# A change to a kernel

A Trainium2 kernel in raw Bass. Each change is traced through the code before it is run; then its result is given, and at the end why.

## The inputs

From the reference program:

~~~python
D_MODEL = 1024
BATCH = 1
SEQ = 256
DEPTH = 2
GRID_W = 64
CTX_LEN = 256
EPS = 1e-6
A_WIDTH = 512
A_CONV = 3
B_HEADS = 4
B_DK = 128
B_DV = 128
B_CONV = 3
B_CHUNK = 64
B_QK = B_HEADS * B_DK
B_VW = B_HEADS * B_DV
IN_EVEN = 3 * A_WIDTH + 2 * B_QK + 2 * B_VW + 4 * B_HEADS
MIX_EVEN = A_WIDTH + B_VW
C_HEADS = 8
C_Q_LORA = 384
C_KV_LORA = 256
C_NOPE = 128
C_ROPE = 64
C_VDIM = 128
C_QBLOCK = 128
IN_ODD = C_Q_LORA + C_KV_LORA + C_ROPE
MIX_ODD = C_HEADS * C_VDIM
ROPE_BASE = 10000.0
P_HEADS = 8
P_NKEYS = 128
P_NEXP = P_NKEYS * P_NKEYS
P_DKEY = 128
P_TOPK = 16
P_BLOCK = 128
N_EVEN = (DEPTH + 1) // 2
N_ODD = DEPTH // 2
kernel_name = 'hybrid_conv_deltanet_mla_peer_dit'
~~~

The reference program's inputs, by name, type and shape:

~~~text
x: float32 [1, 256, 1024]
c: float32 [1, 1024]
ctx: float32 [1, 256, 1024]
c_ctx: float32 [1024]
w_mod: float32 [2, 1024, 6144]
b_mod: float32 [2, 6144]
norm1: float32 [2, 1024]
norm2: float32 [2, 1024]
ev_w_in: float32 [1, 1024, 3600]
ev_a_conv: float32 [1, 3, 512]
ev_qkv_conv: float32 [1, 3, 1536]
ev_a_log: float32 [1, 2, 4]
ev_dt_bias: float32 [1, 2, 4]
ev_o_norm: float32 [1, 128]
ev_w_out: float32 [1, 1024, 1024]
od_w_in: float32 [1, 1024, 704]
od_q_norm: float32 [1, 384]
od_kv_norm: float32 [1, 256]
od_w_uq: float32 [1, 384, 1536]
od_w_ukv: float32 [1, 256, 2048]
od_w_out: float32 [1, 1024, 1024]
p_w_q: float32 [2, 1024, 1024]
p_keys: float32 [2, 8, 2, 128, 64]
p_u: float32 [2, 16384, 1024]
p_v: float32 [2, 16384, 1024]
norm_f: float32 [1024]
~~~

## The kernel

This version passes the check below. Parts that the changes do not touch are left out, as marked.

~~~python
from contextlib import ExitStack
import numpy as np
import concourse.bass as bass
from concourse import mybir
F32 = mybir.dt.float32
U32 = mybir.dt.uint32
ALU = mybir.AluOpType
ACT = mybir.ActivationFunctionType
AX = mybir.AxisListType.X
P = 128
D = 1024
KT = D // P
NTOK = 4
# ... lines 14 to 20 left out
PH = 8
NKEY = 128
TOPK = 16
# ... lines 24 to 38 left out
        self.sem = sem
        self.events = list(events)
        self.at = {e: i + 1 for i, e in enumerate(self.events)}
        assert len(self.at) == len(self.events)
        self.done = 0
    def count(self, event):
        return self.at[event]
    def mark(self, ins, event):
        assert self.events[self.done] == event, (self.events[self.done], event)
        self.done += 1
        ins.then_inc(self.sem, 1)
class Steps:
    def __init__(self, eng, sem):
        self.eng, self.sem, self.n = eng, sem, 0
# ... lines 53 to 70 left out
    for _ in range(n):
        yield
SECOND_CHUNK = 8
def both_chunks(chunk, s):
# ... lines 75 to 77 left out
    both = together(chunk(2 * s), later(2 * s + 1))
# ... lines 79 to 90 left out
    for i, _ in enumerate(y for y in main if y is not PART):
        for _ in range(2):
# ... lines 93 to 129 left out
    tiles = (2 * s, 2 * s + 1)
# ... lines 131 to 156 left out
        g += [("ht", "p0", t, h) for t in tiles for h in range(2)]
# ... lines 158 to 175 left out
def early_groups(g):
    g.append(("mcol",))
    for t in EARLY_TILES:
        g += [("ht", "m1", t, h) for h in range(2)] + [("lkv", t)] + ([("lq", t)] if t >= 2 else [])
# ... lines 180 to 182 left out
    for s in range(PART_STAGES):
        scores, outputs, turns = part_stage(s)
        if scores is not None:
            g += [("sc", 2 * scores + i) for i in range(2)]
        if outputs is not None:
            g.append(("o", outputs))
        if turns is not None:
            g += [("pT", 2 * turns + i) for i in range(2)]
def attention_groups(g):
# ... lines 192 to 203 stand in the diff
    g += [("ht", "p1", 3, h) for h in range(2)]
    for j in range(4):
        g += pair(3, j)
def group_names():
    first = [("ht", "m0", t, h) for t in (0, 1) for h in range(2)]
# ... lines 209 to 223 left out
    for _ in stages:
        pass
def w_in_loads():
    last = {3: ("pq", 0, 1), 4: ("pq", 0, 3), 5: ("pq", 0, 5), 1: ("ga", 0, 3), 2: ("ga", 0, 3),
            0: ("bg", 0, 1), 6: ("z", 1)}
# ... lines 229 to 242 left out
def build(nc, T, out):
    with ExitStack() as ctx:
        def sb(name, shape, dt=F32):
            return ctx.enter_context(nc.sbuf_tensor(name, shape, dt))
        def sem(name):
            return ctx.enter_context(nc.semaphore(name))
# ... lines 249 to 255 left out
        straight = sb("straight", [P, D])
        score_left = sb("score_left", [P, 2 * NKEY])
        cand = sb("cand", [P, TOPK * TOPK])
        cand_left = sb("cand_left", [P, TOPK * TOPK])
        onehot = sb("onehot", [P, 2, TOPK, TOPK])
        iota16 = sb("iota16", [P, TOPK])
        top_val = sb("top_val", [P, 2, TOPK])
        top_idx = sb("top_idx", [P, 2, TOPK], U32)
        best = sb("best", [P, TOPK])
        best_pos = sb("best_pos", [P, TOPK], U32)
        pos_ab = sb("pos_ab", [P, 2, TOPK], U32)
        sel_ab = sb("sel_ab", [P, 2, TOPK])
        gate_stat = sb("gate_stat", [P, 3])
        gate_exp = sb("gate_exp", [P, TOPK])
        expert_cur = sb("expert_cur", [P, 2, TOPK], U32)
        gate_cur = sb("gate_cur", [P, 2, TOPK])
# ... lines 272 to 275 left out
        ps = ctx.enter_context(nc.psum_tensor("ps", [P, 8, 512], F32))
# ... lines 277 to 281 left out
        def rows_of(i):
            return slice(i * HALF, (i + 1) * HALF)
# ... lines 284 to 296 left out
        STREAM = 12288
        hbuf0 = [area(16384, 2, D), area(10240, 2, D, of=wring)]
        def mixer_memory(s):
# ... lines 300 to 308 left out
            shift = STREAM * s
# ... lines 310 to 333 left out
        S = area(27648, 2, 512)
# ... lines 335 to 342 left out
        w_q1 = [wring[:, 8192:10240], area(16384, 2048), wring[:, 0:4096]]
# ... lines 344 to 347 left out
        hT1 = by_tokens(straight[:, :])
# ... lines 349 to 365 left out
        oT = {2: by_tokens(area(4096, D)), 3: by_tokens(area(10240, D, of=wring))}
# ... lines 367 to 369 left out
        shift_p1, scale_p1 = consts[:, P:P + D], wring[:, 11264:12288]
        keys1 = area(21504, PH, P)
        score1 = {2: area(22528, PH, 256), 3: area(18432, PH, 256)}
        hx2_1 = {2: area(27648, D), 3: area(20480, D)}
        qT1 = {(t, j): by_tokens(area(24576 + 1024 * (t - 2) + 256 * j, 256)) for t in (2, 3) for j in range(4)}
        qT1[2, 0] = by_tokens(consts[:, P + D:P + D + 256])
        qT1[2, 1] = by_tokens(consts[:, P + D + 256:P + D + 512])
        peer_gate1 = area(5120, D, of=wring)
        gain_f = area(4096, D, of=wring)
        final = [area(21504, D), area(22528, D)]
# ... lines 380 to 382 left out
        rstd = small[:, 104:128]
# ... lines 384 to 419 left out
        product = Order(sem("product_done"), GROUPS)
# ... lines 421 to 435 left out
        bc_landed = {n: sem("landed_" + "_".join(map(str, n))) for n in bc_names}
# ... lines 437 to 441 left out
        ssq_ready = Order(sem("ssq_ready"), norm_events)
        h_ready = Order(sem("h_ready"), norm_events)
# ... lines 444 to 476 left out
        x_ready = Order(sem("x_ready"), [("m0", t) for t in range(NTOK)] + [("p0", t) for t in range(NTOK)]
                        + [("m1", t) for t in (2, 3)] + [("p1", t) for t in (2, 3)])
# ... lines 479 to 481 left out
        late_names = ["kv1", "ukv", "q_1", "uq_n", "uq_r", "uq_n3", "uq_r3", "ukv_3", "out1_0", "out1_1", "q1_0", "q1_1", "q1_2"]
# ... lines 483 to 489 left out
        stored = sem("stored")
        slot_landed = [sem(f"slot_landed{k}") for k in range(RING)]
        slot_free = sem("slot_free")
        dots_ready = sem("dots_ready")
# ... lines 494 to 499 stand in the diff
        peer_straight = sem("peer_straight_halves_copied")
        gated = Order(sem("gated_sum_ready"), [(0, 0), (0, 1), (0, 2), (1, 2)])
        N_EARLY, N_SECOND_EARLY = GROUPS.index(("mcol",)), GROUPS.index(("ht", "m1", 2, 0))
        N_ATTENTION = GROUPS.index(("st", 0))
        N_LATE = GROUPS.index(("sc", HC))
# ... lines 505 to 523 left out
        def out_bank(pe, name):
            bank, before = place_of[name]
            if before:
                pe.wait_ge(bank_free[bank], before)
            return ps[:, bank, :]
        def in_bank(eng, name):
            eng.wait_ge(product.sem, product.count(name))
            return ps[:, bank_of(name), :]
        def free_bank(ins, name):
            ins.then_inc(bank_free[bank_of(name)], 1)
        def taken(eng, name):
            bank, before = place_of[name]
            eng.wait_ge(bank_free[bank], before + 1)
        def sum_banks_taken(pe, count, banks=range(NBANK_SUMS, NBANK)):
# ... lines 538 to 542 left out
        for name, last, slot in LOADS:
# ... lines 544 to 552 left out
        def load_weight(sp, name, src):
            slot, _, before = load_at[name]
            if before is not None and before[0] == "mod":
                sp.wait_ge(mod_done, MODS.index(before[1:]) + 1)
# ... lines 557 to 562 left out
        def load_half(sp, i):
            c, half = half_at[i]
# ... lines 565 to 604 left out
        def per_head(col):
            return col.unsqueeze(2).broadcast_to((P, HB, P))
# ... lines 607 to 614 left out
        def norm_act(act, stage, t, dst, first):
            e = ssq_ready.count((stage, t)) - 1
            act.wait_ge(*first)
            act_step(nc.scalar.activation(dst, x[:, t, :], ACT.Square, accum_out=ssq[:, e:e + 1]))
            ssq_ready.mark(nc.scalar.activation(rstd[:, e:e + 1], ssq[:, e:e + 1], ACT.Sqrt, bias=eps_col,
                                                scale=1.0 / D), (stage, t))
        def norm_dve(dve, step, stage, t, dst, gain, shift):
            e = ssq_ready.count((stage, t)) - 1
            dve.wait_ge(ssq_ready.sem, e + 1)
            step(nc.vector.reciprocal(rstd[:, e:e + 1], rstd[:, e:e + 1]))
            last = nc.vector.scalar_tensor_tensor(out=dst, in0=x[:, t, :], scalar=rstd[:, e:e + 1], in1=gain,
                                                  op0=ALU.mult, op1=ALU.mult)
# ... lines 627 to 632 stand in the diff
            for half in range(2):
                name = ("ht", stage, t, half)
                bank = out_bank(pe, name)
                for j in range(4):
                    c = 4 * half + j
                    last = nc.tensor.transpose(bank[:, j * P:(j + 1) * P], src[:, c * P:(c + 1) * P], const(IDENT))
                product.mark(last, name)
        def norm_take(eng, copy, stage, t, half, slot, dst=None):
            bank = in_bank(eng, ("ht", stage, t, half))
            free_bank(copy((hT if dst is None else dst)[:, 4 * half:4 * half + 4, tok(slot)], bank.rearrange("p (k t) -> p k t", k=4)),
                      ("ht", stage, t, half))
        def norm_scale_dve(dve, t, dst, stage="m0"):
            e = ssq_ready.count((stage, t)) - 1
            dve.wait_ge(ssq_ready.sem, e + 1)
            dve_step(nc.vector.reciprocal(rstd[:, e:e + 1], rstd[:, e:e + 1]))
            h_ready.mark(nc.vector.tensor_scalar(dst, x[:, t, :], rstd[:, e:e + 1], None, ALU.mult), (stage, t))
        def modulated_act(act, s, t):
            act.wait_ge(column_taken, N_COLUMNS)
            bank = in_bank(act, ("ht", "m0", t, 0))
# ... lines 652 to 672 left out
        act_step, dve_step = Steps(nc.scalar, act_steps), Steps(nc.vector, dve_steps)
# ... lines 674 to 676 left out
        def mixer_dma(sp, s):
# ... lines 678 to 686 left out
            sp.dma_start(m["gate"], mods[0, s, 2].partition_broadcast(P)).then_inc(bc_landed["g0", s], 16)
# ... lines 688 to 690 left out
            sp.dma_start(m["modbc"], mods[0, s, 3:5].partition_broadcast(P)).then_inc(bc_landed["p0", s], 16)
            for c in range(2):
                load_weight(sp, ("w_q0", s, c), T["w_q0"][c])
            if s == 1:
                sp.wait_ge(h_ready.sem, h_ready.count(("p0", last)))
            else:
                sp.wait_ge(osq_ready.sem, osq_ready.count(1))
            sp.dma_start(m["keys"], T["keys"][0]).then_inc(bc_landed["keys0", s], 16)
        WEIGHT_STAGES = 5
        def mixer_act(act, s):
# ... lines 701 to 757 left out
            if s == 0:
                for t in tiles:
                    norm_act(act, "p0", t, m["hx2"][:, t, :], (x_ready.sem, x_ready.count(("m0", t))))
# ... lines 761 to 778 left out
            for i, t in enumerate(tiles):
                norm_act(act, "p0", t, m["hx2"][:, i, :], (x_ready.sem, x_ready.count(("m0", tiles[1]))))
# ... lines 781 to 794 left out
        def mixer_dve(dve, s):
# ... lines 796 to 809 left out
            def chunk(q):
# ... lines 811 to 862 left out
                for lv in BLOCK_LEVELS[1:]:
# ... lines 864 to 872 left out
                    for n, name in (("X", ("XBX", q, lv)), ("Y", ("YBY", q, lv))):
# ... lines 874 to 882 left out
                        dve.sem_inc(xy_ready[k].sem, 1)
# ... lines 884 to 907 left out
                for d in range(2):
# ... lines 909 to 914 left out
                    dve.sem_inc(kd_ready.sem, 1)
# ... lines 916 to 931 left out
                for d in range(2):
                    taken(dve, ("dS", q, d))
                    dve.sem_inc(s_ready.sem, 1)
# ... lines 935 to 951 left out
            if s == 0:
                dve.wait_ge(bc_landed["g0", s], 16)
                dve.wait_ge(bc_landed["p0", s], 16)
# ... lines 955 to 966 left out
            dve.wait_ge(bc_landed["g0", s], 16)
# ... lines 968 to 972 left out
            dve.wait_ge(bc_landed["p0", s], 16)
# ... lines 974 to 989 left out
        def accumulate(dst, pairs, first=True, last=True):
            for i, (l, r) in enumerate(pairs):
                ins = nc.tensor.matmul(dst, l, r, start=first and i == 0, stop=last and i == len(pairs) - 1)
            return ins
        def mixer_pe(pe, s):
# ... lines 995 to 997 left out
            def by_head(name, lhsT, rhs, op=M):
                bank = out_bank(pe, name)
                for h in range(HB):
                    dst = bank[:, h * P:(h + 1) * P]
# ... lines 1002 to 1005 left out
            def by_block(name, lhsT, rhs, plus=None):
                bank = over_blocks(out_bank(pe, name))
                for u in range(2 * HB):
                    for i in range(2):
                        dst, c = bank[rows_of(i), u, :], rows_of(i)
# ... lines 1011 to 1022 left out
            def scores(t, j):
                pe.wait_ge(bc_landed["keys0", s], 16)
# ... lines 1025 to 1254 left out
        def qkv_act(act, s):
# ... lines 1256 to 1302 left out
            for j in range(6):
                centre(j)
                if j == 1:
                    free_bank(A_(expo(s), in_bank(act, ("cum", s))[:, 0:48], ACT.Exp), ("cum", s))
                    taken(act, ("cum", s))
                    act.sem_inc(sp_act, 1)
# ... lines 1309 to 1313 left out
        def qkv_dve(dve, s):
# ... lines 1315 to 1320 left out
            across = (P, 2, 8)
# ... lines 1322 to 1336 left out
            dve.sem_inc(sp_dve, 1)
# ... lines 1338 to 1340 left out
            def taps(j):
# ... lines 1342 to 1351 left out
                dve.sem_inc(conv_ready.sem, 1)
                conv_ready.done += 1
            def over_length(j):
# ... lines 1355 to 1359 left out
                dve.sem_inc(qk_ready, 1)
# ... lines 1361 to 1364 left out
            dve.sem_inc(sp_dve, 1)
# ... lines 1366 to 1430 left out
        def rest_dve(dve, s):
# ... lines 1432 to 1461 left out
            for j in range(2):
# ... lines 1463 to 1466 left out
                dve.sem_inc(ya_ready, 1)
# ... lines 1468 to 1494 left out
        def mod_dve(dve, n):
# ... lines 1496 to 1499 left out
            V.tensor_tensor(row, ps[:, 6 + n % 2, 0:P], row, ALU.add).then_inc(mod_taken, 1)
# ... lines 1501 to 1504 left out
            dve.sem_inc(rows_ready, 1)
# ... lines 1506 to 1521 left out
        def first_block(block):
# ... lines 1523 to 1543 left out
            def _(pool):
                nc.gpsimd.memset(eps_col, EPS).then_inc(eps_ready, 1)
                nc.gpsimd.memset(straight[:, 0:4 * P], 0.0).then_inc(rows_zero, 1)
# ... lines 1547 to 1551 left out
                pool.dma_start(iota16[:, :], T["iota16"]).then_inc(consts_landed, 16)
# ... lines 1553 to 1579 left out
            def _(dve):
# ... lines 1581 to 1591 left out
                dve.sem_inc(slot_free, RING)
                dve_step(nc.vector.memset(S[:, :, :], 0.0))
                dve.sem_inc(s_ready.sem, 1)
# ... lines 1595 to 1653 left out
        def sums_pool(pool, G, par, k, table):
# ... lines 1655 to 1658 left out
            if G == 4 * PH + SHORT_HEADS and k == 0:
                pool.wait_ge(product.sem, product.count(("oT", HC // 2 - 1)))
            nc.gpsimd.indirect_dma_start(
                ring[:, slot, :], None, table,
                bass.IndirectOffsetOnAxis(ap=expert_cur[:, par, k:k + 1], axis=0),
# ... lines 1664 to 1671 stand in the diff
            g = slice(ks[0], ks[-1] + 1)
            act.wait_ge(dots_ready, groups_before(G) + j + 1)
            act_step(nc.scalar.activation(acts[:, par, g], dots[:, par, g], ACT.Gelu))
            act_step(*[nc.scalar.activation(coef[:, par, k:k + 1], acts[:, par, k:k + 1], ACT.Copy,
                                            scale=gate_cur[:, par, k:k + 1])
# ... lines 1677 to 1680 left out
        def gate_exp_act(act, G):
            act.wait_ge(gmax_ready, G + 1)
            nc.scalar.activation(gate_exp[:, :], best[:, :], ACT.Exp, bias=gate_stat[:, 0:1],
                                 accum_out=gate_stat[:, 1:2]).then_inc(gexp_ready, 1)
        def head_act(act, G, par, rank_next, between=lambda: None):
            act.wait_ge(ranked, G + 1)
# ... lines 1687 to 1694 left out
        def tile_sum_act(act, T_, place):
# ... lines 1696 to 1698 left out
            for i in range(2):
                nc.scalar.copy(by_banks(place)[rows_of(i)], crossed_sum(T_, i)).then_inc(peer_crossed, 1)
        def tile_sum_dve(dve, T_, place):
            tile_summed(dve, T_)
            dve.wait_ge(peer_crossed, 2 * T_ + 2)
            nc.vector.tensor_tensor(by_banks(place), by_banks(place), straight_sum(T_), ALU.add).then_inc(peer_straight, 1)
# ... lines 1705 to 1707 left out
        def crossed_residual_dve(dve, T_, t):
            dve.wait_ge(bc_landed[f"pg{T_ // 5}",], 16 if T_ == 5 else 32)
            dve.wait_ge(slot_free, (T_ + 1) * SLOTS - TOPK + SINGLES_FROM + RING)
            if T_ == 3:
                dve.wait_ge(product.sem, product.count(("o", HC // 2 - 1)))
            else:
                dve.wait_ge(product.sem, product.count(("q1", 3, 3)))
            for i in range(2):
                nc.vector.tensor_tensor(by_banks(straight[:, :])[rows_of(i)], crossed_sum(T_, i),
                                        by_banks(last_gate(T_))[rows_of(1 - i)], ALU.mult).then_inc(peer_crossed, 1)
            dve.wait_ge(peer_crossed, 2 * T_ + 2)
            dve_step(nc.vector.tensor_tensor(x[:, t, :], x[:, t, :], straight[:, :], ALU.add))
        def straight_residual_dve(dve, T_, t):
            tile_summed(dve, T_)
            nc.vector.tensor_tensor(by_banks(straight[:, :]), straight_sum(T_), by_banks(last_gate(T_)), ALU.mult).then_inc(
# ... lines 1723 to 1743 left out
        def head_pe(pe, G, between=lambda: None):
            for j, ks in enumerate(groups_of(G)):
# ... lines 1746 to 1750 left out
                pe.wait_ge(diag_ready, G * TOPK + ks[-1] + 1)
# ... lines 1752 to 1761 left out
        def scores_of(G):
            if G >= 4 * PH:
                return score1[G // PH - 2][:, G % PH, :]
            return area(16384 + G * 256, 256)
        def rank_dve(G, par):
            V, step = nc.vector, dve_step
            both = [(p, scores_of(G)[:, p * NKEY:(p + 1) * NKEY], score_left[:, p * NKEY:(p + 1) * NKEY])
                    for p in range(2)]
            square = cand[:, :].rearrange("p (a b) -> p a b", a=TOPK)
            across = (P, 2, TOPK, TOPK)
# ... lines 1772 to 1788 left out
            step(V.max(best[:, 8:16], cand_left[:, :]))
            dve_step.eng.sem_inc(gmax_ready, 1)
            yield
            step(V.max_index(best_pos[:, 8:16], best[:, 8:16], cand_left[:, :]))
            yield
            step(V.tensor_scalar(pos_ab[:, 0, :], best_pos[:, :], 4, None, ALU.logical_shift_right),
                 V.tensor_scalar(pos_ab[:, 1, :], best_pos[:, :], 15, None, ALU.bitwise_and))
            yield
            step(V.tensor_tensor(onehot[:, :, :, :], iota16[:, :].unsqueeze(1).unsqueeze(1).broadcast_to(across),
                                 pos_ab[:, :, :].unsqueeze(3).broadcast_to(across), ALU.is_equal))
            yield
            step(V.tensor_tensor(onehot[:, :, :, :], onehot[:, :, :, :],
                                 top_idx[:, :, :].unsqueeze(2).broadcast_to(across), ALU.mult))
            yield
            step(V.tensor_reduce(sel_ab[:, :, :], onehot[:, :, :, :], AX, ALU.add))
            yield
            dve_step.eng.wait_ge(gexp_ready, G + 1)
            step(V.scalar_tensor_tensor(out=expert_cur[:, par, :], in0=sel_ab[:, 0, :],
                                        scalar=float(NKEY), in1=sel_ab[:, 1, :], op0=ALU.mult, op1=ALU.add),
                 V.reciprocal(gate_stat[:, 2:3], gate_stat[:, 1:2]))
            yield
# ... lines 1810 to 1822 stand in the diff
        def head_dve(dve, G, place, rank_next, rank_after, between=lambda starts: None, sum_before=lambda: None):
            for k in range(TOPK):
                slot = RING_SLOT[G, k]
                dve.wait_ge(slot_landed[slot], SLOT_USE[G, k] * 16)
                ins = nc.vector.tensor_tensor_reduce(
                    out=ring[:, slot, 0:D], in0=ring[:, slot, 0:D], in1=place, scale=1.0, scalar=0.0,
                    op0=ALU.mult, op1=ALU.add, accum_out=dots[:, G % 2, k:k + 1])
# ... lines 1830 to 1838 left out
                if rank_next is not None and k < RANK_STEPS - RANK_EARLY:
# ... lines 1840 to 1861 left out
        def peer_gate_dma(sp):
            for s in range(2):
                sp.dma_start(peer_gate[:, s, :], mods[0, s, 5].partition_broadcast(P)).then_inc(bc_landed["pg0",], 16)
        def peer_residual_dve(dve, layer, t):
            place = tile_place(t + 2 * layer)
            gate = peer_gate1 if layer else peer_gate[:, t // 2, :]
            dve.wait_ge(bc_landed[f"pg{layer}",], 16 if layer else 32)
# ... lines 1869 to 1895 left out
        def load_late(sp, name, dst, src):
            sp.dma_start(dst, src).then_inc(late_landed[name], 16)
        def late_weights(pe, name, where, k):
            pe.wait_ge(late_landed[name], 32 if name == "out1_1" else 16)
            return where.rearrange("p (k n) -> p k n", k=k)
# ... lines 1901 to 1927 left out
        LATENT_PLACE = {"lkv": (QL, KVL, 0), "lq": (0, QL, 1)}
        def latent_act(act, name, t):
            lo, n, i = LATENT_PLACE[name]
# ... lines 1931 to 1938 left out
        def rope(dve, dst, src, t, nh, tmp, last_read=None):
# ... lines 1940 to 1953 left out
        def latent_dve(dve, name, t):
            lo, n, i = LATENT_PLACE[name]
# ... lines 1956 to 1968 left out
            dve.sem_inc(lat_ready.sem, 1)
        def turn_latent_pe(pe, name, t):
# ... lines 1971 to 1973 left out
            lo, n, _ = LATENT_PLACE[source]
# ... lines 1975 to 2006 left out
        def early_pe(pe, tiles):
            sums_copied(pe, max(tiles))
            for t in tiles:
                if t == 0:
                    pe.wait_ge(bc_landed["m1",], 32)
# ... lines 2012 to 2031 left out
        def early_act(act, tiles):
            copy = nc.scalar.copy
            for t in tiles:
                if t == 0:
                    free_bank(copy(small[:, 800:832], in_bank(act, ("mcol",))[:, 0:32]), ("mcol",))
                norm_act(act, "m1", t, xn[t], (x_ready.sem, x_ready.count(("p0", max(t, 1)))))
# ... lines 2038 to 2056 left out
        def early_dve(dve, tiles):
            dve.wait_ge(bc_landed["lat",], 48)
# ... lines 2059 to 2101 left out
        def rope_queries(dve, t):
# ... lines 2103 to 2105 left out
            dve.sem_inc(qr_ready.sem, 1)
# ... lines 2107 to 2160 left out
        def part_act(act):
# ... lines 2162 to 2169 left out
            for s in range(PART_STAGES):
# ... lines 2171 to 2173 left out
                if s % 3 == 1 and s // 3 < HC // 2:
                    for i in range(2):
# ... lines 2176 to 2178 left out
                        if u >= 2:
                            act.wait_ge(product.sem, product.count(("pT", u - 2)))
# ... lines 2181 to 2194 left out
                        dve_step(V.tensor_reduce(smax[:, c], in_bank(dve, ("sc", u))[:, 0:KEYS_EARLY], AX, ALU.max))
# ... lines 2196 to 2204 left out
        def sums_and_mixer(block):
            table = T["experts0"]
            @block.sync
            def _(sp):
# ... lines 2209 to 2215 left out
                sp.dma_start(lat_gain[:, 0:QL], T["q_norm"].partition_broadcast(P)).then_inc(bc_landed["lat",], 16)
                sp.dma_start(lat_gain[:, QL:QL + KVL], T["kv_norm"].partition_broadcast(P)).then_inc(bc_landed["lat",], 16)
                sp.dma_start(rope_cs, T["rope"]).then_inc(bc_landed["lat",], 16)
# ... lines 2219 to 2268 left out
            dve_step(nc.vector.tensor_reduce(smax[:, c], in_bank(dve, ("sc", u)), AX, ALU.max))
            nmax_ready.mark(nc.vector.tensor_scalar(nsmax[:, c], smax[:, c], -SC, None, ALU.mult), u)
        def unit_exp_act(act, u):
            bank = in_bank(act, ("sc", u))
            act.wait_ge(nmax_ready.sem, nmax_ready.count(u))
            if u >= HC + 3:
                act.wait_ge(product.sem, product.count(("pT", u - 3)))
# ... lines 2276 to 2299 left out
            free_bank(nc.vector.tensor_copy(oT[3][:, 2 * p:2 * p + 2, :], by_tokens(in_bank(dve, ("oT", p))[:, 0:256])),
                      ("oT", p))
        def second_block(block):
            @block.sync
            def _(sp):
# ... lines 2305 to 2312 left out
                sp.dma_start(keys1, T["keys1"]).then_inc(bc_landed["keys1",], 16)
# ... lines 2314 to 2316 left out
                sp.wait_ge(product.sem, product.count(("sc", HC + 3)))
                load_late(sp, "q1_1", w_q1[1], T["w_q1_1"])
            @block.gpsimd
            def _(pool):
                pool.wait_ge(x_ready.sem, x_ready.count(("p0", 3)))
                pool.dma_start(shift_p1, mods[1, 1, 3].partition_broadcast(P)).then_inc(bc_landed["p1",], 16)
                pool.dma_start(scale_p1, mods[1, 1, 4].partition_broadcast(P)).then_inc(bc_landed["p1",], 16)
                pool.wait_ge(product.sem, product.count(("qrT", 2)))
                pool.dma_start(gate1, mods[1, 1, 2].partition_broadcast(P)).then_inc(bc_landed["g1",], 16)
            @block.scalar
            def _(act):
# ... lines 2328 to 2331 left out
                norm_act(act, "m1", 3, xn[3], (x_ready.sem, x_ready.count(("p0", 3))))
# ... lines 2333 to 2347 left out
                values_take(act, copy, 3, 0)
                for par in range(2):
                    free_bank(copy(new_probT[:, par], by_tokens(in_bank(act, ("p3T", par)))), ("p3T", par))
                for par in range(2):
                    free_bank(copy(oT_by_parity[:, par], by_tokens(in_bank(act, ("o3T", par)))), ("o3T", par))
# ... lines 2353 to 2372 stand in the diff
                step = dve_step
                norm_scale_dve(dve, 3, xn[3], "m1")
                turned_dve(dve, 3)
                latent_dve(dve, "lkv", 3)
                keys_take(dve, V.tensor_copy, 3, 1)
                parity = [slice(4 * par, 4 * par + 4) for par in range(2)]
                heads = lambda bank: bank.rearrange("p (h n) -> p h n", h=HC // 2)
                over = lambda v: v.unsqueeze(2).broadcast_to((P, HC // 2, P))
                for par, c in enumerate(parity):
                    step(V.tensor_reduce(new_max[:, c], heads(in_bank(dve, ("st", par))), AX, ALU.max))
# ... lines 2383 to 2385 left out
                    dve.sem_inc(merged_max, 1)
                values_take(dve, V.tensor_copy, 3, 1)
                for par, c in enumerate(parity):
# ... lines 2389 to 2391 left out
                    step(V.tensor_tensor(all_sum[:, c], all_sum[:, c], new_sum[:, c], ALU.add))
                    step(V.reciprocal(all_rec[:, c], all_sum[:, c]))
                    step(V.tensor_tensor(alpha_rec[:, c], alpha[:, c], all_rec[:, c], ALU.mult))
                    step(V.tensor_tensor(half_o[:, par], half_o[:, par], over(alpha_rec[:, c]), ALU.mult))
                for par in range(2):
                    bank = heads(in_bank(dve, ("o3", par)))
                    for i in range(4):
                        last = V.scalar_tensor_tensor(out=half_o[:, par, i, :], in0=bank[:, i, :],
                                                      scalar=all_rec[:, 4 * par + i:4 * par + i + 1],
                                                      in1=half_o[:, par, i, :], op0=ALU.mult, op1=ALU.add)
                    free_bank(last, ("o3", par))
                latent_dve(dve, "lq", 3)
                dve.wait_ge(bc_landed["g1",], 16)
# ... lines 2405 to 2416 stand in the diff
                for u in pair_of(0):
                    unit_scale_dve(dve, u)
            @block.tensor
            def _(pe):
                M, TR = nc.tensor.matmul, nc.tensor.transpose
                def query_latent(first, last):
                    w = late_weights(pe, "q_1", w_q_1, KT)
                    bank = out_bank(pe, ("lq", 3))
                    ins = accumulate(bank[:, 0:QL], [(hT1[:, k, :], w[:, k, :]) for k in range(first, last)], first == 0,
                                     last == KT)
                    if last == KT:
# ... lines 2428 to 2431 left out
                norm_pe(pe, "m1", 3, xn[3])
# ... lines 2433 to 2478 left out
                for par in range(2):
                    taken(pe, ("o3T", par))
                    for c in range(2):
                        w = late_weights(pe, f"out1_{c}", w_out1[c], KT)
                        last = accumulate(banks[c], [(oT[2][:, k, :], w[:, k, :]) for k in range(par, KT, 2)], par == 0,
                                          par == 1)
                        if par:
                            product.mark(last, ("out1", 2, c))
                turn_latent_pe(pe, "cqT", 3)
# ... lines 2488 to 2495 stand in the diff
                    taken(pe, ("qn", 3, g))
# ... lines 2497 to 2505 stand in the diff
                    taken(pe, ("ht", "p1", t, half))
            w = late_weights(pe, f"q1_{min(j, 2)}", w_q1[min(j, 2)], KT)
            bank = out_bank(pe, ("q1", t, j))
            for i in range(2):
                c = (2 * (j == 3) + i) * P
                last = accumulate(bank[:, i * P:(i + 1) * P], [(w[:, k, c:c + P], hT1[:, k, :]) for k in range(KT)])
            product.mark(last, ("q1", t, j))
        def s1_pe(pe, t, j):
            pe.wait_ge(bc_landed["keys1",], 16)
            taken(pe, ("q1", t, j))
            for p in range(2):
                bank = out_bank(pe, ("s1", t, j, p))
                for i in range(2):
# ... lines 2519 to 2524 stand in the diff
            for p in range(2):
                name = ("s1", t, j, p)
                free_bank(copy(score1[t][:, 2 * j:2 * j + 2, p * NKEY:(p + 1) * NKEY],
                               in_bank(eng, name)[:, 0:256].rearrange("p (h n) -> p h n", h=2)), name)
        def s1_taken(dve, t, j):
            for p in range(2):
                taken(dve, ("s1", t, j, p))
        def late_pe(pe):
# ... lines 2533 to 2539 left out
            s1_pe(pe, 2, 1)
# ... lines 2541 to 2580 left out
        def late_act(act):
# ... lines 2582 to 2602 left out
            norm_act(act, "p1", 3, hx2_1[3], (x_ready.sem, x_ready.count(("m1", 3))))
# ... lines 2604 to 2617 left out
        def late_dve(dve):
# ... lines 2619 to 2663 left out
            norm_take(dve, nc.vector.tensor_copy, "p1", 3, 1, 0, hT1)
            yield
            yield from blank(2)
            for j in range(4):
                yield
                s1_taken(dve, 3, j)
                yield
        def last_sums(block):
# ... lines 2672 to 2677 left out
            def _(act):
                between = weave(behind(late_act(act)))
                for G in range(G0, 6 * PH):
                    head_act(act, G, G % 2, G < 6 * PH - 1, between)
                    if G == 6 * PH - 2:
                        norm_act(act, "f", 2, final[0], (x_ready.sem, x_ready.count(("p1", 2))))
# ... lines 2684 to 2690 stand in the diff
                for G in range(G0, 6 * PH):
                    head_pe(pe, G, between)
            @block.vector
            def _(dve):
                def at_head(G):
                    if G == 6 * PH - 2:
                        peer_residual_dve(dve, 1, 2)
                    if G == 6 * PH - 1:
# ... lines 2699 to 2705 stand in the diff
                load_late(sp, "q1_2", w_q1[2], T["w_q1_2"])
                sp.wait_ge(product.sem, product.count(("out1", 3, 1)))
                sp.dma_start(peer_gate1, mods[1, 1, 5].partition_broadcast(P)).then_inc(bc_landed["pg1",], 16)
                sp.dma_start(gain_f, T["norm_f"].partition_broadcast(P)).then_inc(bc_landed["nf",], 16)
                for i, t in enumerate(tiles):
                    sp.wait_ge(h_ready.sem, h_ready.count(("f", t)))
                    sp.dma_start(out[tok(i), :], final[i]).then_inc(stored, 16)
# ... lines 2713 to 2716 left out
def constants():
# ... lines 2718 to 2723 left out
    mats += [m for both in zip(pairs, turned) for m in both] + [turned[0], pairs[0]]
# ... lines 2725 to 2733 left out
def kernel(**inputs):
# ... lines 2735 to 2745 left out
    w_in_odd, w_q1 = a["od_w_in"][0], a["p_w_q"][1]
# ... lines 2747 to 2752 left out
    keys1 = a["p_keys"][1].transpose(1, 3, 0, 2).reshape(P, PH, NKEY)
# ... lines 2754 to 2780 left out
~~~

## The check

Each version is built for the chip and then run in the instruction-level simulator with its race detector on. The run must end, and the outputs must be finite and agree with the reference within bounds. A version can fail by a data race, a semaphore race, a deadlock, NaN or inf, wrong values, a read of memory that it has not written, or a refusal by the build. The simulator fills memory that was never written with NaN and refuses most reads of bytes that still belong to an earlier tile.

## Change 1, to the kernel above

~~~diff
--- before.py
+++ after.py
@@ -192,12 +192,12 @@
     g += [("ht", "m1", 3, h) for h in range(2)] + [("lkv", 3), ("ckvT", 3)] + [("kn", 3, i) for i in range(2)]
     g += [("st", 0), ("st", 1), ("v", 3, 0), ("v", 3, 1), ("p3T", 0), ("p3T", 1), ("lq", 3), ("o3", 0), ("o3", 1)]
     g += [("o3T", 0), ("o3T", 1), ("out1", 2, 0), ("out1", 2, 1), ("cqT", 3), ("qr", 3), ("qn", 3, 0)]
-    g += [("ht", "p1", 2, h) for h in range(2)] + [("q1", 2, 0)] + [("s1", 2, 0, p) for p in range(2)]
+    g += [("ht", "p1", 2, h) for h in range(2)] + [("q1h", 0), ("s1h", 0), ("q1h", 1), ("s1h", 1)]
     g += [("qn", 3, 1), ("qrT", 3)]
 def late_groups(g):
     pair = lambda t, j: [("q1", t, j)] + [("s1", t, j, p) for p in range(2)]
     units = lambda name, p: [(name, HC + 2 * p + i) for i in range(2)]
-    g += units("sc", 0) + units("sc", 1) + [("q1", 2, 1)] + units("pT", 0) + [("oT", 0)]
+    g += units("sc", 0) + units("sc", 1) + units("pT", 0) + [("q1", 2, 1)] + [("oT", 0)]
     g += units("sc", 2) + units("pT", 1) + [("s1", 2, 1, p) for p in range(2)] + [("oT", 1)]
     g += units("pT", 2) + units("sc", 3) + [("oT", 2)] + units("pT", 3) + [("oT", 3)]
     g += [("out1", 3, 0), ("out1", 3, 1)] + pair(2, 2) + pair(2, 3)
@@ -494,6 +494,7 @@
         coef_ready = sem("coef_ready")
         diag_ready = sem("diag_ready")
         ranked = sem("head_ranked")
+        half_ranked = sem("first_head_half_ranked")
         gmax_ready = sem("gate_max_ready")
         gexp_ready = sem("gate_exp_ready")
         peer_crossed = sem("peer_crossed_halves_copied")
@@ -627,6 +628,17 @@
             if shift is not None:
                 step(last)
                 last = nc.vector.tensor_tensor(dst, dst, shift, ALU.add)
+            h_ready.mark(last, (stage, t))
+        def norm_gained_dve(dve, step, stage, t, dst, gain, shift):
+            e = ssq_ready.count((stage, t)) - 1
+            step(nc.vector.tensor_tensor(dst, x[:, t, :], gain, ALU.mult))
+            dve.wait_ge(ssq_ready.sem, e + 1)
+            step(nc.vector.reciprocal(rstd[:, e:e + 1], rstd[:, e:e + 1]))
+            if shift is None:
+                last = nc.vector.tensor_scalar(dst, dst, rstd[:, e:e + 1], None, ALU.mult)
+            else:
+                last = nc.vector.scalar_tensor_tensor(out=dst, in0=dst, scalar=rstd[:, e:e + 1], in1=shift, op0=ALU.mult,
+                                                      op1=ALU.add)
             h_ready.mark(last, (stage, t))
         def norm_pe(pe, stage, t, src):
             pe.wait_ge(h_ready.sem, h_ready.count((stage, t)))
@@ -1664,8 +1676,13 @@
             ).then_inc(slot_landed[slot], 16)
         def sums_of_heads_pool(pool, heads, table):
             for G in heads:
-                pool.wait_ge(ranked, G + 1)
+                if G in LAYER_STARTS:
+                    pool.wait_ge(half_ranked, LAYER_STARTS.index(G) + 1)
+                else:
+                    pool.wait_ge(ranked, G + 1)
                 for k in range(TOPK):
+                    if G in LAYER_STARTS and k == TOPK // 2:
+                        pool.wait_ge(ranked, G + 1)
                     sums_pool(pool, G, G % 2, k, table)
         def sums_act(act, G, par, j):
             ks = groups_of(G)[j]
@@ -1810,13 +1827,65 @@
             step(V.tensor_scalar(gate_cur[:, par, :], gate_exp[:, :], gate_stat[:, 2:3], None, ALU.mult))
             dve_step.eng.sem_inc(ranked, 1)
             yield
+        def first_rank_dve(G, par):
+            V, step = nc.vector, dve_step
+            both = [(p, scores_of(G)[:, p * NKEY:(p + 1) * NKEY], score_left[:, p * NKEY:(p + 1) * NKEY])
+                    for p in range(2)]
+            square = cand[:, :].rearrange("p (a b) -> p a b", a=TOPK)
+            def experts_of(lo, hi):
+                across = (P, 2, hi - lo, TOPK)
+                marks = onehot[:, :, lo:hi, :]
+                step(V.tensor_scalar(pos_ab[:, 0, lo:hi], best_pos[:, lo:hi], 4, None, ALU.logical_shift_right),
+                     V.tensor_scalar(pos_ab[:, 1, lo:hi], best_pos[:, lo:hi], 15, None, ALU.bitwise_and))
+                step(V.tensor_tensor(marks, iota16[:, :].unsqueeze(1).unsqueeze(1).broadcast_to(across),
+                                     pos_ab[:, :, lo:hi].unsqueeze(3).broadcast_to(across), ALU.is_equal))
+                step(V.tensor_tensor(marks, marks, top_idx[:, :, :].unsqueeze(2).broadcast_to(across), ALU.mult))
+                step(V.tensor_reduce(sel_ab[:, :, lo:hi], marks, AX, ALU.add))
+                step(V.scalar_tensor_tensor(out=expert_cur[:, par, lo:hi], in0=sel_ab[:, 0, lo:hi],
+                                            scalar=float(NKEY), in1=sel_ab[:, 1, lo:hi], op0=ALU.mult, op1=ALU.add))
+            step(*[V.max(top_val[:, p, 0:8], cur) for p, cur, _ in both])
+            yield
+            step(*[V.max_index(top_idx[:, p, 0:8], top_val[:, p, 0:8], cur) for p, cur, _ in both],
+                 *[V.match_replace(left, top_val[:, p, 0:8], cur, -3e38) for p, cur, left in both])
+            yield
+            step(*[V.max(top_val[:, p, 8:16], left) for p, _, left in both])
+            yield
+            step(*[V.max_index(top_idx[:, p, 8:16], top_val[:, p, 8:16], left) for p, _, left in both],
+                 V.tensor_tensor(square, top_val[:, 0, :].unsqueeze(2).broadcast_to((P, TOPK, TOPK)),
+                                 top_val[:, 1, :].unsqueeze(1).broadcast_to((P, TOPK, TOPK)), ALU.add))
+            yield
+            step(V.max(best[:, 0:8], cand[:, :]))
+            yield
+            step(V.max_index(best_pos[:, 0:8], best[:, 0:8], cand[:, :]),
+                 V.tensor_scalar(gate_stat[:, 0:1], best[:, 0:1], -1.0, None, ALU.mult))
+            yield
+            experts_of(0, 8)
+            dve_step.eng.sem_inc(half_ranked, 1)
+            yield
+            step(V.match_replace(cand_left[:, :], best[:, 0:8], cand[:, :], -3e38))
+            yield
+            step(V.max(best[:, 8:16], cand_left[:, :]))
+            dve_step.eng.sem_inc(gmax_ready, 1)
+            yield
+            step(V.max_index(best_pos[:, 8:16], best[:, 8:16], cand_left[:, :]))
+            yield
+            experts_of(8, 16)
+            yield
+            dve_step.eng.wait_ge(gexp_ready, G + 1)
+            yield
+            step(V.reciprocal(gate_stat[:, 2:3], gate_stat[:, 1:2]))
+            yield
+            step(V.tensor_scalar(gate_cur[:, par, :], gate_exp[:, :], gate_stat[:, 2:3], None, ALU.mult))
+            dve_step.eng.sem_inc(ranked, 1)
+            yield
         RANK_FROM = 9
         RANK_EARLY = TOPK - RANK_FROM
         RANK_STEPS = 14
         QUICK_RANK = 4 * PH + 1
         STAGE_AT = range(TOPK // GRP)
         SUM_AT = 3
-        RANKS = [rank_dve(G, G % 2) for G in range(6 * PH)]
+        LAYER_STARTS = (0, 4 * PH)
+        RANKS = [(first_rank_dve if G in LAYER_STARTS else rank_dve)(G, G % 2) for G in range(6 * PH)]
         def rank_steps(rank, first, last):
             for _ in range(first, last):
                 next(rank)
@@ -2353,20 +2422,22 @@
                 table(ACT.Sqrt)
                 latent_act(act, "lq", 3)
                 turn_latent_act(act, "cqT", 3)
-                norm_act(act, "p1", 2, hx2_1[2], (x_ready.sem, x_ready.count(("m1", 2))))
+                norm_act(act, "p1", 2, straight[:, :], (x_ready.sem, x_ready.count(("m1", 2))))
                 table(ACT.Exp)
                 nope_take(act, copy, 3, 0)
                 norm_take(act, copy, "p1", 2, 0, 0, hT1)
-                q1_take(act, copy, 2, 0)
+                for i in range(2):
+                    first_query_take(act, copy, i)
+                first_scores_take(act, copy, 1)
                 nope_take(act, copy, 3, 1)
                 rope_take(act, copy, 3)
                 gate_exp_act(act, 4 * PH)
                 for u in range(HC, HC + 3):
                     unit_exp_act(act, u)
-                q1_take(act, copy, 2, 1)
                 for u in pair_of(0):
                     unit_turned(act, copy, u)
                 table(ACT.Gelu)
+                q1_take(act, copy, 2, 1)
             @block.vector
             def _(dve):
                 V = nc.vector
@@ -2405,12 +2476,14 @@
                 for c in range(2):
                     residual_half(dve, "out1", "m1", 2, c, gate1, rows1[2])
                 dve.wait_ge(bc_landed["p1",], 32)
-                norm_dve(dve, step, "p1", 2, hx2_1[2], scale_p1, shift_p1)
+                dve.wait_ge(x_ready.sem, x_ready.count(("m1", 2)))
+                norm_gained_dve(dve, step, "p1", 2, hx2_1[2], scale_p1, shift_p1)
                 norm_take(dve, V.tensor_copy, "p1", 2, 1, 0, hT1)
                 rope_queries(dve, 3)
-                s1_take(dve, V.tensor_copy, 2, 0)
-                s1_taken(dve, 2, 0)
+                first_scores_take(dve, V.tensor_copy, 0)
+                taken(dve, ("s1h", 0))
                 rank_steps(RANKS[4 * PH], 0, RANK_STEPS)
+                taken(dve, ("s1h", 1))
                 for p in range(2):
                     for u in pair_of(p):
                         unit_max_dve(dve, u)
@@ -2488,8 +2561,9 @@
                 rope_pe(pe, 3)
                 nope_pe(pe, 3, 0)
                 norm_pe(pe, "p1", 2, hx2_1[2])
-                q1_pe(pe, 2, 0)
-                s1_pe(pe, 2, 0)
+                for i in range(2):
+                    first_query_pe(pe, i)
+                    first_scores_pe(pe, i)
                 nope_pe(pe, 3, 1)
                 turn_rope_pe(pe, 3)
                 for g in range(2):
@@ -2497,9 +2571,9 @@
                 taken(pe, ("qrT", 3))
                 for p in range(2):
                     unit_scores_pe(pe, p)
-                q1_pe(pe, 2, 1)
                 for u in pair_of(0):
                     unit_turn_pe(pe, u)
+                q1_pe(pe, 2, 1)
         def q1_pe(pe, t, j):
             if j == 0:
                 for half in range(2):
@@ -2519,6 +2593,25 @@
                     last = nc.tensor.matmul(bank[:, i * P:(i + 1) * P], qT1[t, j][rows_of(p), i, :],
                                             keys1[rows_of(p), 2 * j + i, :], start=True, stop=True)
                 product.mark(last, ("s1", t, j, p))
+        def first_query_pe(pe, i):
+            if i == 0:
+                for half in range(2):
+                    taken(pe, ("ht", "p1", 2, half))
+            w = late_weights(pe, "q1_0", w_q1[0], KT)
+            product.mark(accumulate(out_bank(pe, ("q1h", i))[:, 0:P], [(w[:, k, i * P:(i + 1) * P], hT1[:, k, :])
+                                                                       for k in range(KT)]), ("q1h", i))
+        def first_scores_pe(pe, i):
+            pe.wait_ge(bc_landed["keys1",], 16)
+            taken(pe, ("q1h", i))
+            bank = out_bank(pe, ("s1h", i))
+            for p in range(2):
+                last = nc.tensor.matmul(bank[:, p * NKEY:(p + 1) * NKEY], qT1[2, 0][rows_of(p), i, :], keys1[rows_of(p), i, :],
+                                        start=True, stop=True)
+            product.mark(last, ("s1h", i))
+        def first_query_take(eng, copy, i):
+            free_bank(copy(qT1[2, 0][:, i, :], in_bank(eng, ("q1h", i))[:, 0:P]), ("q1h", i))
+        def first_scores_take(eng, copy, i):
+            free_bank(copy(score1[2][:, i, :], in_bank(eng, ("s1h", i))[:, 0:2 * NKEY]), ("s1h", i))
         def q1_take(eng, copy, t, j):
             free_bank(copy(qT1[t, j], by_tokens(in_bank(eng, ("q1", t, j))[:, 0:256])), ("q1", t, j))
         def s1_take(eng, copy, t, j):
@@ -2684,7 +2777,7 @@
                     if G % PH == PH - 1:
                         tile_sum_act(act, G // PH, tile_place(G // PH))
                 nc.scalar.activation(small[:, 505:506], eps_col, ACT.Sqrt)
-                norm_act(act, "f", 3, final[1], (x_ready.sem, x_ready.count(("p1", 3))))
+                norm_act(act, "f", 3, straight[:, :], (x_ready.sem, x_ready.count(("p1", 3))))
             @block.tensor
             def _(pe):
                 between = weave(late_pe(pe))
@@ -2699,7 +2792,8 @@
                         dve.wait_ge(bc_landed["nf",], 16)
                         norm_dve(dve, dve_step, "f", 2, final[0], gain_f, None)
                 heads_dve(dve, range(G0, 6 * PH), by_part(behind(late_dve(dve))), at_head)
-                norm_dve(dve, dve_step, "f", 3, final[1], gain_f, None)
+                dve.wait_ge(x_ready.sem, x_ready.count(("p1", 3)))
+                norm_gained_dve(dve, dve_step, "f", 3, final[1], gain_f, None)
             @block.sync
             def _(sp):
                 sp.wait_ge(product.sem, product.count(("out1", 3, 0)))
~~~

### Trace

1. The hunks.
- `attention_groups`: `("q1",2,0)` and `("s1",2,0,p)` become `q1h 0, s1h 0, q1h 1, s1h 1`; in `late_groups`, `("q1",2,1)` moves behind `pT` pair 0.
- New semaphore `half_ranked`.
- New `norm_gained_dve`: gain multiply before the `ssq_ready` wait.
- Pool: heads 0 and 32 wait on `half_ranked`, then on `ranked` at k = 8.
- `first_rank_dve` for G = 0 and 32; writes `expert_cur` in halves.
- ScalarE: Square scratch for ("p1",2) goes to `straight`; new takes; `q1_take(2,1)` moves last.
- VectorE: `x_ready` wait, `first_scores_take(0)`, `taken` of `s1h`.
- TensorE: `first_query_pe`, `first_scores_pe`; `q1_pe(2,1)` moves last.
- Scratch for ("f",3) goes to `straight`; `norm_gained_dve` writes `final[1]`.

2. Mark order. TensorE marks `ht p1 2` (0, 1), `q1h 0`, `s1h 0`, `q1h 1`, `s1h 1`, `qn 3 1`, `qrT 3`, the `sc` units, `pT` pair 0, `q1 2 1`. This equals the lists, so the assert in `mark` holds. Four groups replace three. The code that builds `place_of` is left out.

3. Yields. `first_rank_dve` yields after: max, index, max, index, max, index, `experts_of(0,8)`, match_replace, max, index, `experts_of(8,16)`, the `gexp_ready` wait, reciprocal, gate. That is 14, equal to `RANK_STEPS`. `gmax_ready` and `ranked` each get one increment, as in `rank_dve`.

4. `half_ranked`. It reaches 1 at G = 0 and 2 at G = 32; Pool waits for 1 and 2. The increment follows the stepped write of `expert_cur[:, par, 0:8]`. Gathers k = 0..7 read columns 0..7. Columns 8..15 are read after `ranked >= G+1` at k = 8. The second half writes only columns 8..15, so the early gathers are not overwritten.

5. Deadlock? VectorE's rank waits `gexp_ready >= 33`. ScalarE reaches `gate_exp_act(act, 32)` after taking `q1h 0`, `q1h 1`, `s1h 1`, `qn 3 1` and the rope bank. TensorE's `s1h 0` needs ScalarE's take of `q1h 0`, and `s1h 1` needs its take of `q1h 1`; both takes precede ScalarE's take of `s1h 1`. VectorE frees `s1h 0` before ranking. No cycle appears in the printed lines.

6. Does Square into `straight` collide with `hT1`? `hT1 = by_tokens(straight[:, :])`, so `norm_act("p1", 2, straight)` overwrites it. The earlier reader is `query_latent`, product `("lq",3)`, listed after the other tile-3 latent `("lkv",3)`. ScalarE runs `latent_act(act, "lq", 3)` first, and the Square waits on `x_ready ("m1",2)`, which follows `out1 2`, a later matmul. The next writers are the two `norm_take` copies. They wait on `ht p1 2`, which follows `h_ready`, `ssq_ready` and the stepped Square. The chain orders both sides.

7. `norm_gained_dve` for ("p1",2). It writes `hx2_1[2]` = area 27648 after `x_ready ("m1",2)`, the event that used to release ScalarE's write of the same bytes. ScalarE only reads `x[:, 2]`. The result is (x·gain)·rstd + shift, against (x·rstd)·gain + shift: a rounding difference only.

8. The ("f",3) pair. The Square into `straight` waits on `x_ready ("p1",3)`. The residual routines use `straight` as scratch before updating `x`; the line marking that event is left out. `final[1]` = area 22528 is first written after the same event as before. `dst` is written by a stepped instruction before being rescaled.

9. `first_query_pe`. Output `[:, 0:128]` of its own bank, eight matmuls with `start` on k = 0, weight columns 0..127 for i = 0 and 128..255 for i = 1. This matches `c = i*P` of `q1_pe` at j = 0. The take fills `qT1[2,0][:, i, :]` before `taken(pe, ("q1h", i))` passes.

10. `first_scores_pe`, run by hand for i = 0. One `bank = out_bank(pe, ("s1h", 0))`.
- p = 0: `qT1[2,0][rows_of(0), 0, :]` and `keys1[rows_of(0), 0, :]`, writing columns 0..127.
- p = 1: `rows_of(1)`, writing columns 128..255 of the same bank.

`HALF` is defined in lines left out; two halves index the 128 rows of `straight`, which gives partitions 0..63 and 64..127. The Trainium skill, "TensorE: Matmul & The Clock Gate", states that the row tile follows the operands' start partition and that matmuls in distinct row groups run concurrently, a few nanoseconds apart. These two are therefore row tiles 0 and 64. Each stationary operand has 128 columns, so each writes output partitions 0..127, all four quadrants.

11. Is anything between them? No: the loop holds no wait, and only `last` is marked. In-order start and finish does not prevent overlap. The Trainium skill, "PSUM — Partial Sum Buffer", states that different row tiles may not write one bank at once, that software must separate them, and that such a pair of one tiling mode in one bank and quadrant raises the collision error at 4 or more fp32 columns per matmul. Disjoint columns do not help. The replaced `s1_pe` took `out_bank(pe, ("s1", t, j, p))` per p, so both matmuls into a bank shared one row tile. The new code removes that separation. `start=True` on the second matmul clears bits only, so the values alone would survive. This is a PSUM bank conflict, repeated at i = 1.

12. `score1[2]` readers. Head 32 reads row 0 after `taken(dve, ("s1h",0))`. Head 33 reads row 1, written by ScalarE, after `taken(dve, ("s1h",1))`. The bank layout, p = 0 then p = 1, matches `scores_of`.

13. Moved `q1_take(2,1)`. `s1_pe(pe, 2, 1)` still waits `taken(pe, ("q1",2,1))` before reading `qT1[2,1]`.

14. Weighing. Counts, waits and scratch reuse close on printed lines. The unseparated row-tile writes in `first_scores_pe` occur on every schedule, with nothing earlier found to stop the build or the run. The expected first failure is the PSUM bank conflict at `s1h 0`.

Verdict before the run: it fails with a data race (chance of passing: 22 in 100).

### Result

The version failed with a data race.

~~~text
PsumBankConflict: PSUM bank conflict (core 0): PE WRITE(ps) and the earlier PE WRITE(ps) both use PSUM bank 5, partitions 0-31, and nothing orders them: the earlier instruction is PE instruction #5427 and engine PE is only synchronized with PE instructions through #5426. PSUM collision: two Tensor Engine matmuls from different row tiles (stationary operands at SBUF partitions 0 and 64, tiling mode 64x128) write the same PSUM bank quadrant (partitions 0-127 and 0-127) without ordering. The PE array runs different row tiles of one tiling mode concurrently; on trn2 this is NRT error 1004 (PSUM_COLLISION) at 4 or more fp32 columns per matmul and silently wrong sums at 1-2 columns.
Prior Instruction I-15893 :  PE Matmult wait:S[bank_free5]>=27 out=[dt.float32@ps_set+2560:[[4096, 128], [1, 128]]] in=[dt.float32@arena_set+21504:[[28672, 64], [1, 128]], dt.float32@consts_set+1152:[[1728, 64], [1, 128]]] start_tensor_calc=True stop_tensor_calc=True tile_size=(64, 128) tile_position=(0, 0) 
Current Instruction I-15894 :  PE Matmult out=[dt.float32@ps_set+2688:[[4096, 128], [1, 128]]] in=[dt.float32@arena_set+1856512:[[28672, 64], [1, 128]], dt.float32@consts_set+111744:[[1728, 64], [1, 128]]] start_tensor_calc=True stop_tensor_calc=True tile_size=(64, 128) tile_position=(64, 0)  update:S[product_done]++1
~~~

## Trying a fix

Steps 10 and 11 found this fault. The prior matmul is p = 0 of `first_scores_pe` at tile_position (0, 0), the current one is p = 1 at (64, 0). They are PE #5427 and its successor, both in bank 5, with PE synchronized only through #5426.

~~~diff
--- before.py
+++ after.py
@@ -496,4 +496,5 @@
         ranked = sem("head_ranked")
         half_ranked = sem("first_head_half_ranked")
+        first_half_scored = sem("first_half_scored")
         gmax_ready = sem("gate_max_ready")
         gexp_ready = sem("gate_exp_ready")
@@ -2606,6 +2607,10 @@
             bank = out_bank(pe, ("s1h", i))
             for p in range(2):
+                if p == 1:
+                    pe.wait_ge(first_half_scored, i + 1)
                 last = nc.tensor.matmul(bank[:, p * NKEY:(p + 1) * NKEY], qT1[2, 0][rows_of(p), i, :], keys1[rows_of(p), i, :],
                                         start=True, stop=True)
+                if p == 0:
+                    last.then_inc(first_half_scored, 1)
             product.mark(last, ("s1h", i))
         def first_query_take(eng, copy, i):
~~~

The p = 0 matmul raises `first_half_scored` on completion, to 1 and then 2, and p = 1 waits for `i + 1`, so the two row tiles are ordered for both heads. The second increment follows the first wait, so the count cannot race. Groups, banks and takes stay unchanged. One more semaphore is used, and the total is not printed. A hidden fault in the moved Square scratch or the `expert_cur` halves is the larger risk. Chance of passing: 83 in 100.

The patched version passed the check.

The run confirms that ordering the p = 0 and p = 1 matmuls for both heads satisfies the check; the patched version was not run on a chip. The patch cures the fault with one semaphore and one wait per head. It gives up the overlap of the two row tiles, while the change's early ranking and early gathers stay. A bank per p, as `s1_pe` takes, is another place to mend.

## Why change 1 failed

The rule comes from the message and from the Trainium skill, "PSUM — Partial Sum Buffer", which agree: different row tiles of one tiling mode may not write one bank and quadrant at once, and software must keep them apart. Before the change, `s1_pe` protected these products with `out_bank(pe, ("s1", t, j, p))` inside its p loop.

A chip would be harmed: at 128 fp32 columns per matmul the skill page gives error 1004 (not run on a chip).

The trace in hindsight. Steps 10 and 11 decided it, and they hold. Recounts hold too: 14 yields, `half_ranked` at 1 and 2, `gexp_ready >= 33`, four groups for three.

Step 10 inferred `HALF` from left-out lines; `tile_size=(64, 128)` confirms 64. Step 2 left `place_of` unseen; the message shows bank 5. Steps 5, 6 and 8 rested partly on left-out lines, among them the body of `latent_act` and the mark of ("p1", 3). The patched version's simulator run raises no objection to the scratch reuse of `straight` or to `half_ranked`. The trace named no second fault. The repeat at i = 1 was not reached by the failing run, and the patched version waits there too.

To carry over. When a change packs several matmuls into one PSUM bank, check the start partition of each matmul's operands: different row tiles of one tiling mode writing the same quadrants need separate banks, or a wait or an explicit drain between them, even with disjoint columns.
